# A change to a kernel

A Trainium2 kernel in raw Bass. Each change is traced through the code before it is run; then its result is given, and at the end why.

## The inputs

From the reference program:

~~~python
D_MODEL = 1024
BATCH = 1
SEQ = 256
DEPTH = 2
CHUNK = 64
Q_BLOCK = 128
NORM_EPS = 1e-6
NEG_INF = -1e30
N_EVEN = (DEPTH + 1) // 2
N_ODD = DEPTH // 2
RWKV_HEAD_DIM = 64
RWKV_WIDTH = D_MODEL // 2
RWKV_HEADS = RWKV_WIDTH // RWKV_HEAD_DIM
DECAY_LORA = 64
ICLR_LORA = 64
GATE_LORA = 160
RWKV_GN_EPS = 1e-5 * RWKV_HEAD_DIM
RWKV_SPLITS = (RWKV_WIDTH, 2 * RWKV_WIDTH, 3 * RWKV_WIDTH,
               3 * RWKV_WIDTH + DECAY_LORA, 3 * RWKV_WIDTH + DECAY_LORA + ICLR_LORA)
RWKV_COLS = 3 * RWKV_WIDTH + DECAY_LORA + ICLR_LORA + GATE_LORA
S5_WIDTH = D_MODEL - RWKV_WIDTH
S5_GROUP = 16
S5_GROUPS = S5_WIDTH // S5_GROUP
S5_STATE = 64
S5_DT_MIN = 1e-3
S5_DT_MAX = 1e-1
IN_COLS = RWKV_COLS + S5_WIDTH
MIX_WIDTH = RWKV_WIDTH + S5_WIDTH
DIFF_HEAD_DIM = 64
DIFF_V_DIM = 2 * DIFF_HEAD_DIM
DIFF_HEADS = D_MODEL // DIFF_V_DIM
DIFF_WIDTH = DIFF_HEADS * DIFF_V_DIM
MEM_LEN = 256
MEM_HEADS = 4
MEM_HEAD_DIM = D_MODEL // MEM_HEADS
D_FF = 2816
N_EXPERTS = 8
TOP_K = 2
def setup_inputs(seed=0):
    out = dict(first_inputs(seed))
    for name, value in second_inputs(seed + 1).items():
        if name != "x":
            out[name + "_2"] = value
    return out
def setup_inputs(seed=0):
    import zlib
    import numpy as np
    out = dict(_drawn_inputs(seed))
    spreads = {}
    factors = {'norm_xattn': 4.277,
     'norm_mem': 3.4,
     'xa_q_gain': 3.645,
     'xa_k_gain': 3.684,
     'rw_k_k': 7.463,
     's5_lam_re': 200.0,
     's5_b_glu': 2.719,
     'da_lam_q1': 25.817,
     'q_norm_2': 3.664,
     'conv_b_2': 5.832,
     'da_q_gain': 4.366,
     'da_k_gain': 4.727,
     'da_lam_k2': 4.632,
     'da_sub_gain': 4.121,
     'moe_b_router': 16.68}
    for name, (base, spread) in spreads.items():
        noise = np.random.default_rng([zlib.crc32(name.encode()), seed]).standard_normal(out[name].shape)
        drawn = base * np.exp(spread * noise) if base else spread * noise
        out[name] = jnp.asarray(drawn.astype(out[name].dtype))
    for name, factor in factors.items():
        out[name] = (out[name] * factor).astype(out[name].dtype)
    return out
~~~

## The kernel

This version passes the check below. Parts that the changes do not touch are left out, as marked.

~~~python
from contextlib import ExitStack
import numpy as np
import concourse.bass as bass
from concourse import mybir
F32 = mybir.dt.float32
F32R = mybir.dt.float32r
ALU = mybir.AluOpType
ACT = mybir.ActivationFunctionType
AX_X = mybir.AxisListType.X
P = 128
T = 256
TT = T // P
D = 1024
DT = D // P
# ... lines 15 to 24 left out
NCH = T // 64
# ... lines 26 to 30 left out
def const_arrays():
# ... lines 32 to 36 left out
    causal = np.zeros((P, T), f)
# ... lines 38 to 48 left out
    rows = [strict, upto, strict, -upto]
# ... lines 50 to 53 left out
    rows.append(np.eye(64, dtype=f))
# ... lines 55 to 73 left out
class Signal:
    def __init__(self, sem):
        self.sem, self.base, self.total = sem, 0, 0
    def tick(self, n=1):
        self.total += n
        return n
    def at(self, n):
        return self.base + n
class Chunk:
    def __init__(self, slot, use, src, dst, pos):
        self.slot, self.use, self.src, self.dst, self.pos = slot, use, src, dst, pos
        self.release = None
def build(nc, ins, out, stop):
    with ExitStack() as ctx:
# ... lines 88 to 98 left out
        ident = sb("ident", P)
# ... lines 100 to 105 left out
        bank = [ctx.enter_context(nc.psum_tensor(f"bank{i}", [P, 512], F32)) for i in range(8)]
        EPS_COL, ZERO_COL, GN_COL, RS_COL, NLAM, ONE_COL, HALFPI = range(7)
# ... lines 108 to 128 left out
        block = ctx.enter_context(nc.Block())
# ... lines 130 to 134 left out
                def _(eng):
                    eng.drain().then_inc(fence.sem, 1)
                    eng.wait_ge(fence.sem, n)
# ... lines 138 to 186 left out
        def stream(pe, tiles, x, nk, free, banks, skip=0):
# ... lines 188 to 201 left out
        def ordered(eng, s, ins_):
            ins_.then_inc(s.sem, s.tick())
            eng.wait_ge(s.sem, s.total)
        act_own, dve_own = sig("act_own"), sig("dve_own")
        COLS = {}
        loads = []
        at = [0]
        def vec(name, src, n, w=P, rep=1):
# ... lines 210 to 239 left out
        at[0] = 2 * P
# ... lines 241 to 245 left out
        for a, n, off, w, src in loads:
# ... lines 247 to 254 left out
        def setup():
# ... lines 256 to 259 left out
            consts_in, rows_in, vectors_in = sig("consts_in"), sig("rows_in"), sig("vectors_in")
            turned, moved, cleared = sig("turned"), sig("moved"), sig("cleared")
            @block.gpsimd
            def _(pool):
                pool.memset(tables, 0.0).then_inc(cleared.sem, cleared.tick())
                pool.memset(ones[:], 1.0).then_inc(cleared.sem, cleared.tick())
                for c, v in ((EPS_COL, EPS), (ZERO_COL, 0.0), (GN_COL, 1e-5 * 64), (RS_COL, 9 * LN2), (ONE_COL, 1.0)):
                    pool.memset(misc[:, c:c + 1], v).then_inc(cleared.sem, cleared.tick())
            @block.sync
            def _(sp):
                sp.wait_ge(cleared.sem, cleared.at(1))
                for a, n, off, w, src in pieces:
                    sp.dma_start(tables[a % P:a % P + n, a // P, off:off + w], src)\
                      .then_inc(vectors_in.sem, vectors_in.tick(16))
            @block.scalar
            def _(act):
                act.dma_start(ident[:], ins["c_ident"]).then_inc(consts_in.sem, consts_in.tick(16))
                act.dma_start(half_ones[:], ins["c_half_ones"]).then_inc(consts_in.sem, consts_in.tick(16))
# ... lines 278 to 285 left out
                ordered(act, act_own, act.activation(stat[:, 2:4], stat[:, 0:2], ACT.Ln, scale=1.0 / D,
                                                     bias=misc[:, EPS_COL:EPS_COL + 1]))
# ... lines 288 to 292 left out
            def _(pe):
                pe.wait_ge(consts_in.sem, consts_in.at(32))
                pe.wait_ge(rows_in.sem, rows_in.at(32))
                for i, src in enumerate((xrow, mrow)):
                    if i:
                        pe.wait_ge(moved.sem, moved.at(2))
                    for m in range(DT):
                        n = i * DT + m
                        if n >= 4:
                            pe.wait_ge(dve_own.sem, dve_own.at(n - 3))
                        for t in range(TT):
                            mm = pe.transpose(bank[n % 4][:, t * P:(t + 1) * P], src[:, t, m * P:(m + 1) * P], ident[:])
                        mm.then_inc(turned.sem, turned.tick())
                pe.wait_ge(vectors_in.sem, vectors_in.total)
                for n in range(5):
                    if n == 4:
                        pe.wait_ge(dve_own.sem, dve_own.at(2 * DT))
                    pe.transpose(bank[(4 + n) % 8][:, 0:P], tables[:, n], ident[:]).then_inc(turned.sem, turned.tick())
            @block.vector
            def _(dve):
                for i, dst in enumerate((h, memn)):
                    for m in range(DT):
                        n = i * DT + m
                        dve.wait_ge(turned.sem, turned.at(n + 1))
                        dve.tensor_copy(dst[:, m], bank[n % 4][:, 0:T]).then_inc(dve_own.sem, dve_own.tick())
                for n in range(5):
                    dve.wait_ge(turned.sem, turned.at(2 * DT + n + 1))
# ... lines 320 to 322 left out
        def finish():
            rows = take(TT, D)
            turned, moved, stored = sig("turned"), sig("moved"), sig("stored")
            @block.tensor
            def _(pe):
                for n in range(DT * TT):
                    t, m = divmod(n, DT)
                    if n >= 4:
                        pe.wait_ge(moved.sem, moved.at(n - 3))
                    pe.transpose(bank[n % 4][:, 0:P], h[:, m, t * P:(t + 1) * P], ident[:])\
                      .then_inc(turned.sem, turned.tick())
            @block.vector
            def _(dve):
                for n in range(DT * TT):
                    t, m = divmod(n, DT)
                    dve.wait_ge(turned.sem, turned.at(n + 1))
                    dve.tensor_copy(rows[:, t, m * P:(m + 1) * P], bank[n % 4][:, 0:P])\
                       .then_inc(moved.sem, moved.tick())
            @block.scalar
            def _(act):
                for t in range(TT):
                    act.wait_ge(moved.sem, moved.at(DT * (t + 1)))
                    act.dma_start(out[0, t * P:(t + 1) * P, :], rows[:, t]).then_inc(stored.sem, stored.tick(16))
                act.wait_ge(stored.sem, stored.at(32))
        def norm(x, groups, div, gain, dst, summer=None, eps=EPS_COL, floor=None, work=None, fence=True):
# ... lines 348 to 358 left out
            def _(act):
# ... lines 360 to 362 left out
                for u, unit in enumerate(units):
# ... lines 364 to 367 left out
                    if floor is not None:
                        act.wait_ge(floored.sem, floored.at(u + 1))
                        ordered(act, act_own, act.activation(lnv[:, u % 2, w], rstd[:, u % 2, w], ACT.Ln,
                                                             scale=2.0 ** 18))
                        act.activation(rstd[:, u % 2, w], lnv[:, u % 2, w], ACT.Exp, scale=-0.5,
                                       bias=misc[:, RS_COL:RS_COL + 1]).then_inc(rooted.sem, rooted.tick())
                    else:
                        ordered(act, act_own, act.activation(lnv[:, u % 2, w], bank[4 + u % 4][:, w], ACT.Ln,
                                                             scale=1.0 / div, bias=misc[:, eps:eps + 1]))
# ... lines 377 to 410 left out
        def norm_model(x, name, layer, dst, fence=True):
            norm(x, [list(range(DT))], D, lambda t: colv(name, 1, layer * DT + t), dst, fence=fence)
        def project(x, nk, tiles, evac, by="act", banks=None):
# ... lines 414 to 417 left out
            def _(pe):
                marks.extend(stream(pe, tiles, x, nk, copied, banks))
            @(block.scalar if by == "act" else block.vector)
            def _(eng):
                for n, (_, _, m) in enumerate(tiles):
                    eng.wait_ge(tiles_done.sem, marks[n])
                    evac(eng, n, banks[n % len(banks)][0:m, 0:T]).then_inc(copied.sem, copied.tick())
            end_phase()
        def project_rows(x, nk, parts, dst, banks=None):
# ... lines 427 to 430 left out
            def _(pe):
                n = 0
                for c, a, w, _ in parts:
                    need(pe, c)
                    for t in range(TT):
                        if n >= len(banks):
                            pe.wait_ge(copied.sem, copied.at(n - len(banks) + 1))
                        for k in range(nk):
                            mm = pe.matmul(banks[n % len(banks)][:, 0:w], x[:, k, t * P:(t + 1) * P],
                                           c.dst[:, k, a:a + w], start=k == 0, stop=k == nk - 1)
                        mm.then_inc(tiles_done.sem, tiles_done.tick())
                        marks.append(tiles_done.total)
# ... lines 443 to 445 left out
            def _(act):
                n = 0
                for c, a, w, to in parts:
                    for t in range(TT):
                        act.wait_ge(tiles_done.sem, marks[n])
                        act.activation(dst[:, t, to:to + w], banks[n % len(banks)][:, 0:w], ACT.Copy)\
                           .then_inc(copied.sem, copied.tick())
                        n += 1
            end_phase()
        def tiles_of(chunks, widths=None):
            return [(c, a, min(P, c.dst.shape[2] - a)) for c in chunks for a in range(0, c.dst.shape[2], P)]
        def add_to_h(eng, n, ps):
            return eng.tensor_tensor(h[:, n], ps, h[:, n], ALU.add)
# ... lines 459 to 543 stand in the diff
                for i in range(N + 2):
                    if i < N:
# ... lines 546 to 579 stand in the diff
                    dve.tensor_scalar(xm[:, t], memn[:, t], colv("norm_mem", 1, l * DT + t), None, ALU.mult)\
                       .then_inc(scaled.sem, scaled.tick())
            norm_model(h, "norm_xattn", l, x, fence=False)
            @block.tensor
            def _(pe):
                pe.wait_ge(scaled.sem, scaled.at(DT))
            ck = col_chunks(ins["xa_w_kv"][l][:, 0:D], range(0, D + 1, 256))
            project(xm, DT, tiles_of(ck), lambda e, n, ps: e.activation(k[:, n], ps, ACT.Copy))
            norm(k, heads, 256, lambda t: colv("xa_k_gain", 1, 2 * l + t % 2), k, fence=False)
            cq = col_chunks(ins["xa_w_q"][l], range(0, D + 1, 256))
            project(x, DT, tiles_of(cq), lambda e, n, ps: e.activation(q[:, n], ps, ACT.Copy))
            norm(q, heads, 256, lambda t: colv("xa_q_gain", 1, 2 * l + t % 2), q, fence=False)
            cv = col_chunks(ins["xa_w_kv"][l][:, D:2 * D], range(0, D + 1, 256))
            project_rows(xm, DT, [(c, 0, 256, 256 * i) for i, c in enumerate(cv)], v)
            o = x
            items = []
            for hd in range(4):
                for qt in range(TT):
# ... lines 598 to 606 stand in the diff
            release(mark)
        def up_and_down(xp, acts, parts, free):
            x_lo, acts_lo = sig("x_lo"), sig("acts_lo")
            marks = []
            @block.tensor
            def _(pe):
                for n in range(2 * FT):
# ... lines 614 to 625 left out
                    marks.append(tiles_done.total)
# ... lines 627 to 641 left out
        def norm_in_parts(name, layer, xp, work, parts):
# ... lines 643 to 646 left out
            def _(pe):
                for t in range(DT):
                    pe.wait_ge(squared.sem, squared.at(t + 1))
                    mm = pe.matmul(bank[6][:, 0:T], ones[:], sq[:, t], start=t == 0, stop=t == DT - 1)
                mm.then_inc(summed.sem, summed.tick())
            @block.scalar
            def _(act):
# ... lines 654 to 658 left out
                ordered(act, act_own, act.activation(rstd[:, 1], bank[6][:, 0:T], ACT.Ln, scale=1.0 / D,
                                                     bias=misc[:, EPS_COL:EPS_COL + 1]))
                act.activation(rstd[:, 0], rstd[:, 1], ACT.Exp, scale=-0.5).then_inc(rooted.sem, rooted.tick())
                for t in range(DT):
                    act.wait_ge(normed.sem, normed.at(t + 1))
                    act.activation(xp[:, 0, t], sq[:, t], ACT.Copy).then_inc(x_hi.sem, x_hi.tick())
# ... lines 665 to 688 left out
        def round_act(act, i, prod, acts):
            act.wait_ge(sig("multiplied").sem, sig("multiplied").at(i + 1))
            act.activation(acts[:, 0, i], prod[:, i % 2], ACT.Copy).then_inc(sig("acts_hi").sem, sig("acts_hi").tick())
# ... lines 692 to 694 left out
            def _(pool):
                for i in range(FT):
                    pool.wait_ge(acts_hi.sem, acts_hi.at(i + 1))
                    pool.tensor_tensor(acts[:, 1, i], prod[:, i % 2], acts[:, 0, i].bitcast(F32), ALU.subtract)\
                        .then_inc(acts_lo.sem, acts_lo.tick())
# ... lines 700 to 750 left out
        def add_down(value, dst=None):
            dst = h if dst is None else dst
            @block.vector
            def _(dve):
                dve.wait_ge(tiles_done.sem, value)
                for b in range(4):
                    two = dst[:, 2 * b:2 * b + 2]
                    src = bank[4 + b][:, :].rearrange("p (a b) -> p a b", a=2)
                    if dst is h:
                        dve.tensor_tensor(two, src, two, ALU.add)
                    else:
                        dve.tensor_copy(two, src)
# ... lines 763 to 766 left out
            def _(dve):
                for t in range(DT):
                    dve.wait_ge(normed.sem, normed.at(t + 1))
                    dve.tensor_tensor(h[:, t], h[:, t], y[:, t], ALU.add)
            end_phase()
        def load_const(dst, name, where=None):
            s_ = sig("consts_in")
            @block.scalar
            def _(act):
                act.dma_start(dst, ins[name]).then_inc(s_.sem, s_.tick(16))
        def diff_mixer():
            mark = used[0]
            x = take(DT, T)
# ... lines 780 to 792 stand in the diff
                    dve.tensor_tensor(lam[:, i:i + 1], colv(a), colv(b), ALU.mult)\
                       .then_inc(lam_ready.sem, lam_ready.tick())
                dve.tensor_scalar(misc[:, 8:9], colv("da_sub_gain"), 1.0 - LAMBDA_INIT, None, ALU.mult)
            @block.tensor
            def _(pe):
                pe.wait_ge(lam_ready.sem, lam_ready.at(2))
                pe.matmul(bank[5][:, 0:2], ones[:], lam[:, 0:2], start=True, stop=True)\
                  .then_inc(summed_lam.sem, summed_lam.tick())
            @block.scalar
            def _(act):
                act.wait_ge(summed_lam.sem, summed_lam.at(1))
                act.activation(lam[:, 2:4], bank[5][:, 0:2], ACT.Exp).then_inc(lam_ready.sem, lam_ready.tick())
                act.wait_ge(consts_in.sem, consts_in.at(16))
            @block.vector
            def _(dve):
                dve.wait_ge(lam_ready.sem, lam_ready.at(3))
                ordered(dve, dve_own, dve.tensor_tensor(lam[:, 4:5], lam[:, 3:4], lam[:, 2:3], ALU.subtract))
                dve.tensor_scalar(misc[:, NLAM:NLAM + 1], lam[:, 4:5], -LAMBDA_INIT, None, ALU.add)
# ... lines 811 to 814 left out
            project(x, DT, tiles_of(cqk),
                    lambda e, n, ps: e.activation(qk[:, n], ps, ACT.Copy))
# ... lines 817 to 819 left out
            project_rows(x, DT, [(c, 0, 256, 256 * i) for i, c in enumerate(cv)], v)
            single = [[t] for t in range(DT)]
            @block.vector
            def _(dve):
                for c in range(2):
                    r = slice(64 * c, 64 * c + 64)
                    dve.tensor_copy(kz[r, :, c, :], k[r])
            end_phase()
# ... lines 828 to 841 stand in the diff
            project(o, DT, tiles_of(co), add_to_h, by="dve")
            release(mark)
        t5 = {}
        def relative_bias():
            bias = t5["bias"] = take(6, T)
            mark = used[0]
# ... lines 848 to 850 left out
            consts_in, product, ready = sig("consts_in"), sig("bias_product"), sig("bias_ready")
# ... lines 852 to 857 left out
            def _(pe):
                pe.wait_ge(consts_in.sem, consts_in.total)
# ... lines 860 to 864 left out
                      .then_inc(flipped.sem, flipped.tick())
            @block.vector
            def _(dve):
                dve.wait_ge(consts_in.sem, consts_in.total)
                dve.wait_ge(product.sem, product.at(1))
                dve.tensor_tensor(vec_[0:6, :], bank[0][0:6, 0:384], future[0:6, :], ALU.add)\
# ... lines 871 to 877 stand in the diff
                act.dma_start(board, vec_[0:6, :]).then_inc(boarded.sem, boarded.tick(16))
                act.wait_ge(boarded.sem, boarded.at(16))
                diagonals = bass.AP(board.tensor, 0, [[1, P], [384, 6], [1, T]])
                act.dma_start(hank, diagonals).then_inc(boarded.sem, boarded.tick(16))
            end_phase()
            release(mark)
        def hybrid(l):
# ... lines 885 to 888 left out
            causal = take(T)
            aq, akz, av = take(3, T), take(6, T), take(TT, 384)
            fq, fkz, fv = take(3, T), take(6, T), take(TT, 384)
            cq, ckv = take(2, T), take(1, T)
            mq, mk, mv = take(5, T), take(4, T), take(TT, T)
# ... lines 894 to 896 left out
            consts_in = sig("consts_in")
            load_const(causal, "c_causal")
# ... lines 899 to 902 left out
            def _(pool):
                pool.memset(akz, 0.0)
                pool.memset(fkz, 0.0)
            @block.vector
            def _(dve):
                dve.tensor_copy(sel[0:6], ident[0:6, 0:6, None].to_broadcast([6, 6, T]))
            @block.scalar
            def _(act):
                act.wait_ge(consts_in.sem, consts_in.total)
# ... lines 912 to 945 left out
            def _(pe):
                for k in range(DT):
                    mm = pe.matmul(bank[0][0:6, 0:T], cf[1].dst[:, k, P:P + 6], x[:, k], start=k == 0, stop=k == DT - 1)
                mm.then_inc(tiles_done.sem, tiles_done.tick())
                cf[1].release = (tiles_done.sem, tiles_done.total)
# ... lines 951 to 953 left out
            def _(dve):
                dve.wait_ge(tiles_done.sem, got)
                ordered(dve, dve_own, dve.tensor_scalar(z[r6], bank[0][r6, 0:T], colv("b_f", 1, l)[r6], None, ALU.add))
                dve.scalar_tensor_tensor(out=az[r6], in0=z[r6], scalar=-1.0, in1=z[r6], op0=ALU.mult, op1=ALU.max)\
                   .then_inc(ready.sem, ready.tick())
            @block.scalar
            def _(act):
                act.wait_ge(ready.sem, ready.at(1))
                ordered(act, act_own, act.activation(lz[r6], az[r6], ACT.Exp, scale=-1.0))
                act.activation(az[r6], lz[r6], ACT.Ln, bias=misc[r6, ONE_COL:ONE_COL + 1])\
                   .then_inc(ready.sem, ready.tick())
# ... lines 965 to 980 left out
            turned, rotated = sig("turned"), sig("rotated")
            @block.tensor
            def _(pe):
                for t in range(TT):
                    mm = pe.matmul(bank[t][:, 0:T].rearrange("p (a b) -> p a b", a=4), ckv[:, 0, t * P:(t + 1) * P],
                                   ukv.dst[:, 0].rearrange("p (a two b) -> p a two b", a=4, two=2)[:, :, 1, :],
# ... lines 987 to 989 left out
                for i in range(5):
                    if i >= 2:
                        pe.wait_ge(rotated.sem, rotated.at(i - 1))
                    pe.matmul(bank[2 + i % 2][0:96, 0:T], swap[0:96], mq[0:96, i], start=True, stop=True)\
                      .then_inc(turned.sem, turned.tick())
            got2 = tiles_done.total
            @block.scalar
            def _(act):
                act.wait_ge(tiles_done.sem, got2)
                for t in range(TT):
                    act.activation(mv[:, t], bank[t][:, 0:T], ACT.Copy)
            @block.vector
            def _(dve):
                for i in range(5):
                    dve.wait_ge(turned.sem, turned.at(i + 1))
                    ordered(dve, dve_own, dve.tensor_tensor(rot[0:96, 0], bank[2 + i % 2][0:96, 0:T], sin[0:96], ALU.mult))
                    ordered(dve, dve_own, dve.tensor_tensor(rot[0:96, 1], mq[0:96, i], cos[0:96], ALU.mult))
# ... lines 1007 to 1011 left out
            o = x
            bias = t5["bias"]
            items = []
            for hd in range(16):
                for qt in range(TT):
                    qs, nk = slice(qt * P, (qt + 1) * P), (qt + 1) * P
# ... lines 1018 to 1036 stand in the diff
            project(o, DT, tiles_of(co), lambda e, n, ps: e.activation(y[:, n], ps, ACT.Copy))
            residual_norm(y, "ln_mix_post_2", l)
            release(mark)
        def conv_ffn(l):
            mark = used[0]
            w = ins["w_up_2"][l]
# ... lines 1043 to 1058 left out
            def _(act):
                for n in range(NT + 2):
                    i = 2 * (n // 4) + n % 2
                    if n < NT:
# ... lines 1063 to 1066 left out
                        act.activation(u[:, n % 4], bank[n % 4][:, 0:T], ACT.Identity, scale=taps(f"w{l}2", n),
                                       bias=taps(f"b{l}", n)).then_inc(based.sem, based.tick())
# ... lines 1069 to 1121 left out
        def s5(hn, yb):
            G, S = 32, 16
# ... lines 1124 to 1141 left out
            def _(act):
# ... lines 1143 to 1149 left out
                for i, n in enumerate(("s5_c_re", "s5_c_im")):
                    rows = ins[n][0].rearrange("g i p -> (g i) p").rearrange("(m q) p -> q m p", q=P)
                    for a in range(2):
                        act.dma_start(cn[:, i, :, 64 * a:64 * a + 64], rows).then_inc(loaded.sem, loaded.tick(16))
                act.wait_ge(loaded.sem, loaded.at(16 * 8))
                act.activation(dt[0:64], ldt[0:64, 0:G:2], ACT.Exp)
                act.activation(dt[64:P], ldt[64:P, 1:G:2], ACT.Exp).then_inc(ready.sem, ready.tick())
            @block.gpsimd
            def _(pool):
                pool.memset(wide, 0.0).then_inc(zeroed.sem, zeroed.tick())
                pool.memset(ct, 0.0).then_inc(zeroed.sem, zeroed.tick())
# ... lines 1161 to 1175 left out
            def _(act):
                act.wait_ge(ready.sem, ready.at(2))
                act.activation(mag, t0, ACT.Exp).then_inc(act_own.sem, act_own.tick())
                act.activation(sinw[:, :, 0], th, ACT.Sin).then_inc(act_own.sem, act_own.tick())
                act.activation(k1, s_h, ACT.Sin).then_inc(ready.sem, ready.tick())
            @block.vector
            def _(dve):
# ... lines 1183 to 1208 left out
                spread, turned, filled = sig("s5_spread"), sig("turned"), sig("s5_filled")
                for i in range(2):
                    if i:
                        dve.wait_ge(turned.sem, turned.at(4))
                    for a in range(2):
                        for q in range(4):
                            ins_ = dve.tensor_copy(wide[64 * a:64 * a + 64, q:S:4, (2 * q + a) * 16:(2 * q + a + 1) * 16],
                                                   bb[64 * a:64 * a + 64, i, q:S:4, :])
                    ins_.then_inc(spread.sem, spread.tick())
                m = 1
                while m < T:
                    cm, sm = (v[:, :, m - 1:m].to_broadcast([P, S, m]) for v in (cosw, sinw))
# ... lines 1221 to 1229 left out
            spread, turned, filled = sig("s5_spread"), sig("turned"), sig("s5_filled")
            @block.tensor
            def _(pe):
                for i in range(2):
                    pe.wait_ge(spread.sem, spread.at(i + 1))
                    for b in range(4):
# ... lines 1236 to 1239 left out
                        mm.then_inc(turned.sem, turned.tick())
                pe.wait_ge(loaded.sem, loaded.at(16 * 8))
                for i in range(2):
                    for m in range(4):
                        mm = pe.transpose(bank[4 + i][:, m * P:(m + 1) * P], cn[:, i, m], ident[:])
                    mm.then_inc(turned.sem, turned.tick())
            @block.scalar
            def _(act):
                for i in range(2):
                    for b in range(4):
                        act.wait_ge(turned.sem, turned.at(4 * i + b + 1))
# ... lines 1251 to 1253 left out
                for i in range(2):
                    act.wait_ge(turned.sem, turned.at(9 + i))
                    src = bank[4 + i][:, :].rearrange("p (a b) -> p a b", a=4)
# ... lines 1257 to 1286 left out
            def _(dve):
                def o(i_):
                    ordered(dve, dve_own, i_)
                for j in range(S):
                    b = j % 2
                    src = bank[b][:, :].rearrange("p (a b) -> p a b", a=2)
# ... lines 1293 to 1297 left out
                    dve.tensor_tensor(pb[:, b], src, ss, ALU.mult).then_inc(modulated.sem, modulated.tick())
                    dve.wait_ge(modulated.sem, modulated.at(j + 1))
                    dve.tensor_tensor(mod[:, b, 0], pa[:, b, 0], pb[:, b, 1], ALU.add).then_inc(dve_own.sem, dve_own.tick())
                    o(dve.tensor_tensor(mod[:, b, 1], pa[:, b, 1], pb[:, b, 0], ALU.subtract))
                    dve.tensor_tensor_scan(z[:, b, 0], mags[:, j:j + 1].to_broadcast([P, T]), mod[:, b, 0], 0.0,
                                           ALU.mult, ALU.add).then_inc(dve_own.sem, dve_own.tick())
                    o(dve.tensor_tensor_scan(z[:, b, 1], mags[:, j:j + 1].to_broadcast([P, T]), mod[:, b, 1], 0.0,
                                             ALU.mult, ALU.add))
                    dve.tensor_tensor(mod[:, b], z[:, b], cc, ALU.mult).then_inc(dve_own.sem, dve_own.tick())
                    o(dve.tensor_tensor(pb[:, b], z[:, b], ss, ALU.mult))
                    dve.tensor_tensor(pa[:, b, 0], mod[:, b, 0], pb[:, b, 1], ALU.subtract)\
                       .then_inc(dve_own.sem, dve_own.tick())
# ... lines 1310 to 1318 left out
            def _(act):
                act.activation(u, u, ACT.Gelu_apprx_tanh)
# ... lines 1321 to 1325 left out
            def _(dve):
                dve.tensor_tensor(yb, u, sg, ALU.mult)
            end_phase()
            release(mark)
        def rwkv(hn, ya):
# ... lines 1331 to 1337 left out
            kz, bz = take(8, T), take(8, T)
# ... lines 1339 to 1351 left out
            based, shifted, loaded = sig("based"), sig("shifted"), sig("lora_loaded")
            marks = []
            @block.vector
            def _(dve):
                dve.tensor_scalar(om[:, 0:16], colv("mu", 16), -1.0, 1.0, ALU.mult, ALU.add)\
                   .then_inc(shifted.sem, shifted.tick())
                dve.tensor_scalar(om[:, 16:20], colv("rw_k_a", 4), -1.0, 1.0, ALU.mult, ALU.add)
            @block.gpsimd
            def _(pool):
                pool.memset(kz, 0.0)
                pool.memset(bz, 0.0)
            @block.tensor
            def _(pe):
                marks.extend(stream(pe, tiles, hn, DT, shifted, bank[0:4], 1))
            @block.scalar
            def _(act):
# ... lines 1368 to 1370 left out
                act.wait_ge(shifted.sem, shifted.at(1))
# ... lines 1372 to 1378 left out
            def _(dve):
                for n, (d, j) in enumerate(dsts):
                    m = tiles[n][2]
                    dve.wait_ge(based.sem, based.at(n + 1))
                    dve.scalar_tensor_tensor(out=d[0:m, j, 1:T], in0=bank[n % 4][0:m, 0:T - 1],
                                             scalar=colv("mu", 1, n)[0:m], in1=d[0:m, j, 1:T], op0=ALU.mult,
                                             op1=ALU.add).then_inc(shifted.sem, shifted.tick())
            end_phase()
            @block.scalar
            def _(act):
                act.activation(lo[0:64, 0], lo[0:64, 0], ACT.Tanh)
                act.activation(lo[:, 2], lo[:, 2], ACT.Sigmoid)
                act.activation(lo[0:32, 3], lo[0:32, 3], ACT.Sigmoid)
            end_phase()
            raised, taken = sig("lora_product"), sig("lora_taken")
            @block.tensor
            def _(pe):
                n = 0
                for part in range(3):
                    for j in range(4):
# ... lines 1399 to 1407 left out
                        mm.then_inc(raised.sem, raised.tick())
                        n += 1
            @block.scalar
            def _(act):
                for n in range(12):
                    part, j = divmod(n, 4)
                    act.wait_ge(raised.sem, raised.at(n + 1))
                    src = bank[n % 4][:, 0:T]
# ... lines 1416 to 1421 left out
            def _(dve):
                for j in range(4):
                    dve.tensor_scalar(kk[:, j], k[:, j], colv("rw_k_k", 1, j), None, ALU.mult)
# ... lines 1425 to 1428 left out
            turned = sig("turned")
            @block.vector
            def _(dve):
# ... lines 1432 to 1434 left out
                for j in range(4):
                    for cc in range(NCH):
                        s = slice(cc * 64, cc * 64 + 64)
                        dve.tensor_tensor_scan(cum[:, j, s], ones[:, 0:64], ld[:, j, s], 0.0, ALU.mult, ALU.add)\
                           .then_inc(dve_own.sem, dve_own.tick())
                dve.wait_ge(dve_own.sem, dve_own.total)
# ... lines 1441 to 1457 left out
                for q in range(2):
                    rows = slice(64 * q, 64 * q + 64)
# ... lines 1460 to 1469 left out
            def _(act):
                act.wait_ge(ready.sem, ready.at(1))
                act.activation(el, cum, ACT.Exp).then_inc(act_own.sem, act_own.tick())
# ... lines 1473 to 1477 left out
            def _(pe):
                pe.wait_ge(ready.sem, ready.at(2))
                for j in range(4):
                    pe.matmul(bank[j][:, 0:T], half_ones[:], a[:, j], start=True, stop=True)\
                      .then_inc(summed.sem, summed.tick())
# ... lines 1483 to 1485 left out
            consts_in = sig("consts_in")
            @block.tensor
            def _(pe):
                for n in range(3 * NCH):
                    src, cc = (kf, bf, v)[n // NCH], n % NCH
# ... lines 1491 to 1496 left out
            def _(act):
                for n in range(3 * NCH):
                    act.wait_ge(turned.sem, turned.at(n + 1))
                    act.activation((kct, bct, vt)[n // NCH][0:64, n % NCH], bank[n % 4][0:64, :], ACT.Copy,
                                   scale=-1.0 if n // NCH == 1 else 1.0).then_inc(copied.sem, copied.tick())
                act.wait_ge(consts_in.sem, consts_in.total)
# ... lines 1503 to 1514 left out
            def _(pe):
                for cc in range(NCH):
                    for i, z in enumerate((kz, bz)):
                        for hh in range(2):
# ... lines 1519 to 1521 left out
                            for q in range(4):
                                hd = hh * 4 + q
# ... lines 1524 to 1609 left out
            def _(pool):
                pool.memset(state, 0.0).then_inc(s_ready.sem, s_ready.tick())
# ... lines 1612 to 1653 left out
            def _(dve):
                for cc in range(NCH):
                    dve.wait_ge(s_made.sem, s_made.at(cc + 1))
                    dve.wait_ge(o_made.sem, o_made.at(cc + 1))
                    for q in range(2):
                        rows = slice(64 * q, 64 * q + 64)
# ... lines 1660 to 1671 left out
            def _(pe):
                for j in range(4):
                    pe.matmul(bank[j][:, 0:T], half_ones[:], ot[:, j], start=True, stop=True)\
                      .then_inc(summed.sem, summed.tick())
            @block.vector
            def _(dve):
                for j in range(4):
                    dve.wait_ge(summed.sem, summed.at(j + 1))
                    dve.scalar_tensor_tensor(out=ot[:, j], in0=bank[j][:, 0:T], scalar=-1.0 / 64, in1=ot[:, j],
                                             op0=ALU.mult, op1=ALU.add)
# ... lines 1682 to 1684 left out
            def _(dve):
                for j in range(4):
                    ordered(dve, dve_own, dve.scalar_tensor_tensor(out=ot[:, j], in0=ot[:, j], scalar=colv("rw_ln_b", 1, j),
                                                                   in1=bonus[:, j], op0=ALU.add, op1=ALU.add))
                dve.tensor_tensor(ya, ot, g, ALU.mult)
            end_phase()
            release(mark)
        def moe():
# ... lines 1693 to 1705 left out
            consts_in = sig("consts_in")
            @block.gpsimd
            def _(pool):
                for v_ in (pick_, gates_, place_):
                    pool.memset(v_[:, :, E:E + 1], 0.0)
# ... lines 1711 to 1714 left out
            turned, copied, routed, chosen, placed = (sig(n) for n in ("turned", "copied", "routed", "chosen", "placed"))
# ... lines 1716 to 1815 left out
            gated, multiplied, y_out, mixed, added = (
# ... lines 1817 to 2141 left out
~~~

## The check

Each version is built for the chip and then run in the instruction-level simulator with its race detector on. The run must end, and the outputs must be finite and agree with the reference within bounds. A version can fail by a data race, a semaphore race, a deadlock, NaN or inf, wrong values, a read of memory that it has not written, or a refusal by the build. The simulator fills memory that was never written with NaN and refuses most reads of bytes that still belong to an earlier tile.

## Change 1, to the kernel above

~~~diff
--- before.py
+++ after.py
@@ -459,85 +459,85 @@
         def attend(items):
             mark = used[0]
             C = len(items[0]["comps"])
-            biased = items[0]["comps"][0][1] is not None
-            s = take(2, C, T)
-            p = take(2, C, T)
-            pt = take(2, 2, P)
-            small = take(2, 8)
+            shifted, p, pt = take(3, C, T), take(4, C, T), take(3, 2, P)
+            small = take(4, 8)
             scored, soft_in, raised, weighed = sig("scored"), sig("soft_in"), sig("raised"), sig("weighed")
             turned, moved, mixed, stored = sig("turned"), sig("moved"), sig("mixed"), sig("out_copied")
             N = len(items)
-            @block.tensor
-            def _(pe):
-                for i in range(N + 2):
+            def scores(i):
+                return bank[i % 4][:, 0:C * T].rearrange("p (a b) -> p a b", a=C)
+            @block.tensor
+            def _(pe):
+                for i in range(N + 3):
                     if i < N:
-                        it = items[i]
+                        nk = items[i]["nk"]
+                        if i >= 4:
+                            pe.wait_ge(soft_in.sem, soft_in.at(C * (i - 3)))
                         for c in range(C):
-                            if i >= 2:
-                                pe.wait_ge(raised.sem, raised.at(C * (i - 1)))
-                            b = bank[(i % 2) * 2 + c]
-                            prods = it["comps"][c][0]
+                            prods = items[i]["comps"][c][0]
                             for n, (l, r) in enumerate(prods):
-                                mm = pe.matmul(b[:, 0:it["nk"]], l, r, start=n == 0, stop=n == len(prods) - 1)
+                                mm = pe.matmul(scores(i)[:, c, 0:nk], l, r, start=n == 0, stop=n == len(prods) - 1)
                             mm.then_inc(scored.sem, scored.tick())
-                    if 1 <= i <= N:
-                        j = i - 1
+                    if 2 <= i < N + 2:
+                        j = i - 2
                         pe.wait_ge(weighed.sem, weighed.at(j + 1))
                         if j >= 2:
                             pe.wait_ge(moved.sem, moved.at(j - 1))
                         for kt in range(items[j]["nk"] // P):
                             mm = pe.transpose(bank[4 + j % 2][:, kt * P:(kt + 1) * P],
-                                              p[:, j % 2, 0, kt * P:(kt + 1) * P], ident[:])
+                                              p[:, j % 4, 0, kt * P:(kt + 1) * P], ident[:])
                         mm.then_inc(turned.sem, turned.tick())
-                    if i >= 2:
-                        j = i - 2
-                        it = items[j]
+                    if i >= 3:
+                        j = i - 3
+                        kts = items[j]["nk"] // P
                         pe.wait_ge(moved.sem, moved.at(j + 1))
                         if j >= 2:
                             pe.wait_ge(stored.sem, stored.at(j - 1))
-                        for m, (base, rows, val, _) in enumerate(it["outs"]):
-                            for kt in range(it["nk"] // P):
+                        base, rows, vals, _ = items[j]["out"]
+                        for m, val in enumerate(vals):
+                            for kt in range(kts):
                                 mm = pe.matmul(bank[6 + j % 2][base:base + rows, m * P:(m + 1) * P], val(kt),
-                                               pt[:, j % 2, kt], start=kt == 0, stop=kt == it["nk"] // P - 1)
+                                               pt[:, j % 3, kt], start=kt == 0, stop=kt == kts - 1)
                         mm.then_inc(mixed.sem, mixed.tick())
             @block.vector
             def _(dve):
-                for i in range(N + 1):
+                for i in range(N + 4):
                     if i < N:
-                        it = items[i]
-                        nk = it["nk"]
+                        nk = items[i]["nk"]
                         for c in range(C):
                             dve.wait_ge(scored.sem, scored.at(C * i + c + 1))
-                            src = bank[(i % 2) * 2 + c][:, 0:nk]
-                            sm = small[:, i % 2, 4 * c:4 * c + 4]
-                            if biased:
-                                if i >= 2:
-                                    dve.wait_ge(raised.sem, raised.at(C * (i - 2) + c + 1))
-                                ordered(dve, dve_own, dve.scalar_tensor_tensor(
-                                    out=s[:, i % 2, c, 0:nk], in0=it["comps"][c][1], scalar=it["comps"][c][2], in1=src,
-                                    op0=ALU.mult, op1=ALU.add))
-                                src = s[:, i % 2, c, 0:nk]
-                            ordered(dve, dve_own, dve.tensor_reduce(sm[:, 0:1], src, AX_X, ALU.max))
-                            dve.tensor_scalar(sm[:, 1:2], sm[:, 0:1], -it["scale"], None, ALU.mult)\
+                            if i >= 3:
+                                dve.wait_ge(raised.sem, raised.at(C * (i - 3) + c + 1))
+                            dve.tensor_tensor_reduce(out=shifted[:, i % 3, c, 0:nk], in0=scores(i)[:, c, 0:nk],
+                                                     in1=items[i]["comps"][c][1], scale=-items[i]["scale"],
+                                                     scalar=3e38, op0=ALU.add, op1=ALU.min,
+                                                     accum_out=small[:, i % 4, 4 * c:4 * c + 1])\
                                .then_inc(soft_in.sem, soft_in.tick())
-                    if i >= 1:
+                    if 1 <= i <= N:
                         j = i - 1
                         nk = items[j]["nk"]
-                        sm = small[:, j % 2]
+                        sm = small[:, j % 4]
                         dve.wait_ge(raised.sem, raised.at(C * (j + 1)))
                         for c in range(C):
                             ordered(dve, dve_own, dve.reciprocal(sm[:, 4 * c + 3:4 * c + 4], sm[:, 4 * c + 2:4 * c + 3]))
                         if C == 2:
                             ordered(dve, dve_own, dve.tensor_scalar(sm[:, 7:8], sm[:, 7:8], misc[:, NLAM:NLAM + 1],
                                                                     None, ALU.mult))
-                            ordered(dve, dve_own, dve.tensor_scalar(p[:, j % 2, 0, 0:nk], p[:, j % 2, 0, 0:nk],
+                            ordered(dve, dve_own, dve.tensor_scalar(p[:, j % 4, 0, 0:nk], p[:, j % 4, 0, 0:nk],
                                                                     sm[:, 3:4], None, ALU.mult))
-                            dve.scalar_tensor_tensor(out=p[:, j % 2, 0, 0:nk], in0=p[:, j % 2, 1, 0:nk],
-                                                     scalar=sm[:, 7:8], in1=p[:, j % 2, 0, 0:nk], op0=ALU.mult,
+                            dve.scalar_tensor_tensor(out=p[:, j % 4, 0, 0:nk], in0=p[:, j % 4, 1, 0:nk],
+                                                     scalar=sm[:, 7:8], in1=p[:, j % 4, 0, 0:nk], op0=ALU.mult,
                                                      op1=ALU.add).then_inc(weighed.sem, weighed.tick())
                         else:
-                            dve.tensor_scalar(p[:, j % 2, 0, 0:nk], p[:, j % 2, 0, 0:nk], sm[:, 3:4], None, ALU.mult)\
+                            dve.tensor_scalar(p[:, j % 4, 0, 0:nk], p[:, j % 4, 0, 0:nk], sm[:, 3:4], None, ALU.mult)\
                                .then_inc(weighed.sem, weighed.tick())
+                    if i >= 4:
+                        j = i - 4
+                        base, rows, vals, dst = items[j]["out"]
+                        dve.wait_ge(mixed.sem, mixed.at(j + 1))
+                        src = bank[6 + j % 2][base:base + rows, 0:len(vals) * P]
+                        dve.tensor_copy(dst, src.rearrange("p (a b) -> p a b", b=P))\
+                           .then_inc(stored.sem, stored.tick())
             @block.scalar
             def _(act):
                 act.preload_act_table_set(LN_EXP)
@@ -546,34 +546,32 @@
                         nk = items[i]["nk"]
                         for c in range(C):
                             act.wait_ge(soft_in.sem, soft_in.at(C * i + c + 1))
-                            if i >= 2:
-                                act.wait_ge(turned.sem, turned.at(i - 1))
-                            src = s[:, i % 2, c, 0:nk] if biased else bank[(i % 2) * 2 + c][:, 0:nk]
-                            sm = small[:, i % 2, 4 * c:4 * c + 4]
-                            act.activation(p[:, i % 2, c, 0:nk], src, ACT.Exp, bias=sm[:, 1:2], scale=items[i]["scale"],
-                                           accum_out=sm[:, 2:3]).then_inc(raised.sem, raised.tick())
-                    if 1 <= i <= N:
-                        j = i - 1
+                            if i >= 4:
+                                act.wait_ge(turned.sem, turned.at(i - 3))
+                            sm = small[:, i % 4, 4 * c:4 * c + 4]
+                            act.activation(p[:, i % 4, c, 0:nk], shifted[:, i % 3, c, 0:nk], ACT.Exp, bias=sm[:, 0:1],
+                                           scale=-1.0, accum_out=sm[:, 2:3]).then_inc(raised.sem, raised.tick())
+                    if i >= 2:
+                        j = i - 2
                         nk = items[j]["nk"]
                         act.wait_ge(turned.sem, turned.at(j + 1))
-                        if j >= 2:
-                            act.wait_ge(mixed.sem, mixed.at(j - 1))
-                        act.activation(pt[:, j % 2, 0:nk // P], bank[4 + j % 2][:, 0:nk].rearrange("p (a b) -> p a b", b=P),
+                        if j >= 3:
+                            act.wait_ge(mixed.sem, mixed.at(j - 2))
+                        act.activation(pt[:, j % 3, 0:nk // P],
+                                       bank[4 + j % 2][:, 0:nk].rearrange("p (a b) -> p a b", b=P),
                                        ACT.Copy).then_inc(moved.sem, moved.tick())
-                    if i >= 2:
-                        j = i - 2
-                        act.wait_ge(mixed.sem, mixed.at(j + 1))
-                        for m, (base, rows, _, dst) in enumerate(items[j]["outs"]):
-                            ins_ = act.activation(dst, bank[6 + j % 2][base:base + rows, m * P:(m + 1) * P], ACT.Copy)
-                        ins_.then_inc(stored.sem, stored.tick())
             end_phase()
             release(mark)
         def cross_attention(l):
             mark = used[0]
             x, xm = take(DT, T), take(DT, T)
             q, k, v = take(DT, T), take(DT, T), take(TT, D)
+            no_bias = take(T)
             heads = [[2 * i, 2 * i + 1] for i in range(4)]
             scaled = sig("memory_scaled")
+            @block.gpsimd
+            def _(pool):
+                pool.memset(no_bias, 0.0)
             @block.vector
             def _(dve):
                 for t in range(DT):
@@ -598,9 +596,9 @@
                     qs = slice(qt * P, (qt + 1) * P)
                     items.append({
                         "nk": T, "scale": 256 ** -0.5,
-                        "comps": [([(q[:, t, qs], k[:, t, :]) for t in heads[hd]], None, None)],
-                        "outs": [(0, P, (lambda kt, m=2 * hd + m: v[:, kt, m * P:(m + 1) * P]), o[:, 2 * hd + m, qs])
-                                 for m in range(2)]})
+                        "comps": [([(q[:, t, qs], k[:, t, :]) for t in heads[hd]], no_bias)],
+                        "out": (0, P, [(lambda kt, m=m: v[:, kt, m * P:(m + 1) * P]) for m in heads[hd]],
+                                o[:, 2 * hd:2 * hd + 2, qs])})
             attend(items)
             co = col_chunks(ins["xa_w_o"][l], range(0, D + 1, 256))
             project(o, DT, tiles_of(co), add_to_h, by="dve")
@@ -780,13 +778,16 @@
             qk, v = take(2 * DT, T), take(TT, D)
             q, k = qk[:, 0:DT], qk[:, DT:2 * DT]
             kz = take(DT, 2, T)
-            distance = take(T)
+            distance, bias = take(T), take(DT, T)
             lam = take(8)
             lam_ready, summed_lam, consts_in = sig("lam_ready"), sig("summed_lam"), sig("consts_in")
             load_const(distance, "c_distance")
             @block.gpsimd
             def _(pool):
                 pool.memset(kz, 0.0)
+                pool.wait_ge(consts_in.sem, consts_in.at(16))
+                for hd in range(DT):
+                    pool.tensor_scalar(bias[:, hd], distance, -8.0 * 2.0 ** (-8.0 * (hd + 1) / DT), None, ALU.mult)
             @block.vector
             def _(dve):
                 for i, (a, b) in enumerate((("da_lam_q1", "da_lam_k1"), ("da_lam_q2", "da_lam_k2"))):
@@ -828,14 +829,12 @@
             o = x
             items = []
             for hd in range(DT):
-                slope = 2.0 ** (-8.0 * (hd + 1) / DT)
                 for qt in range(TT):
                     qs, nk = slice(qt * P, (qt + 1) * P), (qt + 1) * P
                     items.append({
                         "nk": nk, "scale": 0.125,
-                        "comps": [([(q[:, hd, qs], kz[:, hd, c, 0:nk])], distance[:, T - nk:T], -slope * 8.0)
-                                  for c in range(2)],
-                        "outs": [(0, P, (lambda kt, m=hd: v[:, kt, m * P:(m + 1) * P]), o[:, hd, qs])]})
+                        "comps": [([(q[:, hd, qs], kz[:, hd, c, 0:nk])], bias[:, hd, T - nk:T]) for c in range(2)],
+                        "out": (0, P, [lambda kt, m=hd: v[:, kt, m * P:(m + 1) * P]], o[:, hd:hd + 1, qs])})
             attend(items)
             norm(o, single, P, lambda t: misc[:, 8:9], o)
             co = col_chunks(ins["da_w_o"][0], range(0, D + 1, 256))
@@ -871,7 +870,7 @@
                    .then_inc(ready.sem, ready.tick())
                 for n in range(6):
                     dve.wait_ge(flipped.sem, flipped.at(n + 1))
-                    dve.tensor_copy(bias[:, n], bank[1 + n][:, 0:T])
+                    dve.tensor_scalar(bias[:, n], bank[1 + n][:, 0:T], 8.0, None, ALU.mult)
             @block.scalar
             def _(act):
                 act.wait_ge(ready.sem, ready.at(1))
@@ -1018,19 +1017,20 @@
                     if hd < 6:
                         i = hd
                         prods = [(aq[:, i // 2, qs], akz[:, i, 0:nk])]
-                        comp, scale, val = (prods, bias[:, i, T - nk:T], 8.0), 0.125, (av, 64 * i)
+                        comp, scale, val = (prods, bias[:, i, T - nk:T]), 0.125, (av, 64 * i)
                     elif hd < 10:
                         i = hd - 6
                         prods = [(mq[0:96, i, qs], mk[0:96, i, 0:nk])]
-                        comp, scale, val = (prods, causal[:, T - nk:T], 1.0), 96 ** -0.5, (mv, 64 * i)
+                        comp, scale, val = (prods, causal[:, T - nk:T]), 96 ** -0.5, (mv, 64 * i)
                     else:
                         i = hd - 10
                         prods = [(fq[:, i // 2, qs], fkz[:, i, 0:nk]), (sel[r6, i, 0:P], nd[r6, 0:nk]),
                                  (dq[r6, qs], sel[r6, i, 0:nk])]
-                        comp, scale, val = (prods, causal[:, T - nk:T], 1.0), 0.125, (fv, 64 * i)
+                        comp, scale, val = (prods, causal[:, T - nk:T]), 0.125, (fv, 64 * i)
                     base = 64 * (hd % 2)
-                    items.append({"nk": nk, "scale": scale, "comps": [comp], "outs": [
-                        (base, 64, (lambda kt, v=val: v[0][:, kt, v[1]:v[1] + 64]), o[base:base + 64, hd // 2, qs])]})
+                    items.append({"nk": nk, "scale": scale, "comps": [comp], "out": (
+                        base, 64, [lambda kt, v=val: v[0][:, kt, v[1]:v[1] + 64]],
+                        o[base:base + 64, hd // 2:hd // 2 + 1, qs])})
             attend(items)
             y = take(DT, T)
             co = col_chunks(ins["w_o_2"][l], range(0, D + 1, 256))
~~~

### Trace

1. Hunks in order.
- `attend`: `s` becomes `shifted` (3 slots), `p` has 4, `pt` 3, `small` 4. Scores move from `bank[(i % 2) * 2 + c]` to `scores(i)`, a view of `bank[i % 4]` that holds all C components. The PE loop is N+3 and DVE N+4.
- DVE: a `tensor_tensor_reduce` replaces the bias add, max and negate; DVE also takes the output copy on banks 6 and 7.
- ACT: exp reads `shifted` with scale -1; the output copy is gone.
- `cross_attention`: a zero `no_bias`, and `out` covering two columns of `o`.
- `diff_mixer`: `bias` [DT, T], made by gpsimd from `distance`; C = 2.
- `relative_bias`: the copy is multiplied by 8. `hybrid`: comps without a scalar, one `out` each.

2. Arithmetic. The new instruction stores (score + bias) times -scale and takes the minimum into `small[..., 4c]`, so the minimum is -max(scale·(score+bias)). Exp of -1·shifted plus that minimum is exp(scale·(score+bias) - max). The diff_mixer bias is distance times -8·slope, as the removed `-slope * 8.0` gave; `relative_bias` puts the removed factor 8.0 into the table; causal had 1.0; cross-attention adds zero. Does the seed 3e38 spoil the minimum? Any score below it wins. The values match.

3. Slots. `shifted[i % 3]` at i = 3, c = 0 overwrites item 0, and `raised.at(C * (i - 3) + c + 1)` = 1 says that ACT has read it. `p[i % 4]` at i = 4 waits for `turned.at(1)`, so item 0 has been transposed, and that transpose followed `weighed`, so `p[:, 0, 1]` has been used too. `small` column 4c at i = 4 overwrites the bias of item 0, whose exp finished under `raised` at least C + c + 1. Column 4c+2 at i = 4 follows `turned.at(1)`, after the reciprocal of item 0. `pt[j % 3]` at j = 3 waits `mixed.at(1)`, which is item 0. All four close.

4. Banks 4 to 7. The transpose for j = 2 into bank 4 waits `moved.at(1)`, so ACT has emptied item 0. The mix for j = 2 into bank 6 waits `stored.at(1)`, now raised by the DVE copy of item 0. In cross-attention the two values m = 0 and 1 share a bank, but each group is finished before the next starts, and `mixed` ticks only after both. These banks close.

5. Does the longer pipeline cycle? Take a middle trip, i = 6. PE scores 6 waits for soft_in through item 2 (DVE trip 2). It then transposes item 4 (weighed in DVE trip 5) and mixes item 3 (moved in ACT trip 5). DVE trip 6 needs scored 6, raised for item 5 (ACT trip 5), and mixed for item 2, which PE did in trip 5. ACT trip 6 needs soft_in 6 and turned for item 4, which PE issues in trip 6 after `weighed` of DVE trip 5. No engine needs a later trip of another. At the end, PE trip N+2 mixes item N-1, ACT trip N+1 moved it, and DVE trip N+3 stores it. The first trips carry no slot waits. No deadlock.

6. Score banks between items. At i = 4 PE writes bank 0 after `soft_in.at(C * 1)`, that is, both components of item 0 have been read by DVE. Nothing else reads a score bank, since exp now reads `shifted`. Between items the bank is safe.

7. Score banks within an item. For C = 2 the view is `bank[i % 4][:, 0:512]`: component 0 in columns 0-255, component 1 in 256-511, so 2048 bytes, exactly one bank. Do the two components overlap in time on two engines? On PE, item 0:
- matmul into `scores(0)[:, 0, 0:128]`, then `mm.then_inc(scored.sem, ...)`, giving 1;
- matmul into `scores(0)[:, 1, 0:128]`, then scored 2.

No wait stands between them: `soft_in` is waited on once, before the c loop, and only for i >= 4. On DVE, c = 0 waits `scored.at(C * i + c + 1)` = 1, then `tensor_tensor_reduce` reads `scores(0)[:, 0]` from bank 0. At scored = 1 PE is free to write component 1 into the same bank, on the same 128 partitions. Nothing orders that write with the DVE read. The columns are disjoint, but the Trainium skill's PSUM page says that TensorE writing and VectorE reading one bank × quadrant at once collides even at disjoint columns, is not stalled, and mostly returns wrong data. The removed code gave each component a bank, `(i % 2) * 2 + c`, so this pairing is new.

Is the clearing of bits by the second `start` a separate fault? Component 0 is one finished matmul and nothing accumulates onto it later, so the clearing loses no sum.

8. Does the overlap recur? For i = 5, scored 11 releases DVE onto bank 1 while PE writes scored 12's matmul into bank 1; the same at every item with C = 2, which only `diff_mixer` makes (`for c in range(2)`). Cross-attention and hybrid have C = 1, where scored ticks once per bank after the last product.

DVE could arrive late, after component 1 has landed, when it is busy with an earlier item. Item 0 has no earlier DVE work in the loop, though: DVE sits at the wait for 1, while the PE's next matmul is already issued.

9. Other new operands. `tensor_tensor_reduce` takes one PSUM tensor and one SBUF tensor, within the one-PSUM-input rule. `bias` in diff_mixer: gpsimd waits `consts_in.at(16)` before reading `distance`; it touches SBUF only, and the `end_phase()` calls before `attend` stand between it and the first use. `no_bias` is cleared before the `project` phases in the same way. The bodies of `end_phase` and `take` are left out. Space grows by about 15 KiB per partition in `diff_mixer`, and the total cannot be formed from the printed lines.

10. The output copy. `dst` is `o[..., hd:hd + 1, qs]` or two columns, and `src` is viewed as [rows, len(vals), 128], so the shapes agree. For base 64, source and destination both start at partition 64. `o = x` is last read by the projections before `attend`.

11. Weighing. Slots, semaphore counts and arithmetic hold. The one fault is in step 7: packing both differential components into one bank while `scored` still ticks per component leaves a PE write and a DVE read of that bank unordered. It is present at the first item of `diff_mixer`, before any output can be compared. The forecast is a PSUM bank conflict reported as a race; the remaining doubt is whether the detector counts accesses to disjoint columns of a bank.

Verdict before the run: it fails with a data race (chance of passing: 17 in 100).

### Result

The version failed with a data race.

~~~text
PsumBankConflict: PSUM bank conflict (core 0): DVE READ(bank0) and the earlier PE WRITE(bank0) both use PSUM bank 0, partitions 0-31, and nothing orders them: the earlier instruction is PE instruction #3456 and engine DVE is only synchronized with PE instructions through #3455.
Prior Instruction I-6858 :  PE Matmult out=[dt.float32@bank0_set+256:[[512, 128], [1, 128]]] in=[dt.float32@scratch_set+8448:[[33600, 128], [1, 128]], dt.float32@scratch_set+2048:[[33600, 128], [1, 128]]] start_tensor_calc=True stop_tensor_calc=True tile_size=(128, 128) tile_position=(0, 0)  update:S[scored]++1
Current Instruction I-7012 : DVE TENSOR_TENSOR_REDUCE_ADD_MIN wait:S[scored]>=9 out=[dt.float32@scratch_set+14600:[[33600, 128], [1, 128]], dt.float32@scratch_set+18952:[[33600, 128], [1, 1]]] in=[dt.float32@bank0_set:[[512, 128], [1, 128]], dt.float32@scratch_set+12672:[[33600, 128], [1, 128]], 300000000000000000000000000000000000000, -0.125] isa_opcode=174 verify=True op_name=TENSOR_TENSOR_REDUCE_ADD_MIN rd1_en=True subdim=0 shape=CustomDveShape.TTSS imm2=0.0 row=1 perf_max=0 stateful=False 
~~~

## Trying a fix

Step 7 found it. The message names bank 0: the PE matmult into `bank0_set+256` is component 1 of item 0, and the DVE reduce behind `S[scored]>=9` reads component 0. DVE must wait until both components of the item have landed.

~~~diff
--- before.py
+++ after.py
@@ -506,5 +506,5 @@
                         nk = items[i]["nk"]
                         for c in range(C):
-                            dve.wait_ge(scored.sem, scored.at(C * i + c + 1))
+                            dve.wait_ge(scored.sem, scored.at(C * (i + 1)))
                             if i >= 3:
                                 dve.wait_ge(raised.sem, raised.at(C * (i - 3) + c + 1))
~~~

With C = 2 both matmuls of an item now precede either DVE read of its bank, and `soft_in.at(C * (i - 3))` still holds back the next writer. PE issues both components without a wait between them, so no cycle arises; with C = 1 the count is unchanged. No space or tick is added. The remaining risk is a later fault in `diff_mixer` or `hybrid` that the first stop hid, which the closed slots make small. Chance of passing: 88 in 100.

The patched version passed the check.

The run confirms that waiting for `scored.at(C * (i + 1))` removes the reported conflict and that no later fault stops the check; the patched version was not run on a chip. The patch cures the fault and gives up only the overlap of DVE's component 0 read with PE's component 1 matmul. The try's "DVE must wait" is too strong: a bank per component, as in the removed `bank[(i % 2) * 2 + c]`, would also do, if PE's wait on `soft_in` were moved to fit: with C = 2 the four banks then hold only two items, so item i must wait until both components of item i - 2 have been read.

## Why change 1 failed

The deciding rule is on the PSUM page of the Trainium skill: TensorE writing and VectorE reading one bank × quadrant at once collide even at disjoint columns. Before the change, `bank[(i % 2) * 2 + c]` kept the two components apart, so a tick per component was enough. A chip would be harmed whenever the two overlap: an error status and mostly wrong data in the read (not run).

The trace in hindsight. The forecast was right. Step 7 decided it, and it holds: one bank for both components, a tick per component, and no order between the first read and the second matmul. Step 8's "the PE's next matmul is already issued" is a timing guess, which the verdict does not need, since the message reports missing order. Step 9 rests on the left-out `end_phase` and `take`. The result settles step 11's doubt: the detector counts disjoint columns of one bank. The slot and cycle checks of steps 3 to 6 also fit the patched version, which changes only DVE's wait on `scored`.

To carry over. When a change packs several matmul outputs into one PSUM bank, check that each write to that bank on the reader's quadrants, and not only the write of the columns it reads, is ordered with the read: either the reader's wait covers the write, or the write waits for the read.
